# A change to a kernel

A Trainium2 kernel in Tile. Each change is traced through the code before it is run; then its result is given, and at the end why.

## The inputs

From the reference program:

~~~python
D_MODEL = 1024
BATCH = 1
SEQ = 128
DEPTH = 2
DEC_BATCH = 1
DEC_SEQ = 1024
PAST_LEN = 128
GRID_W = 64
MLA_HEADS = 8
Q_LORA = 256
KV_LORA = 128
QK_NOPE = 64
QK_ROPE = 32
V_HEAD = 64
QK_HEAD = QK_NOPE + QK_ROPE
MLA_W = MLA_HEADS * V_HEAD
CONV_W = 256
CONV_GROUPS = 4
RET_HEADS = 4
RET_DK = 64
RET_DV = 64
RET_W = RET_HEADS * RET_DV
RET_CHUNK = 128
MIX_W = MLA_W + CONV_W + RET_W
IN_COLS = Q_LORA + KV_LORA + QK_ROPE + 3 * CONV_W + 2 * RET_HEADS * RET_DK + 2 * RET_W
FFN_HIDDEN = ((8 * D_MODEL // 3 + 255) // 256) * 256
Q_BLOCK = 128
ROPE_THETA = 10000.0
EPS = 1e-6
kernel_name = "hybrid_mla_conv_retention_dit_step"
_drawn_inputs = setup_inputs
def setup_inputs(seed: int = 0) -> dict:
    key = jax.random.key(seed)
    ks = jax.random.split(key, 25)
    f32 = jnp.float32
    def nrm(k, shape, scale=1.0):
        return jax.random.normal(k, shape, f32) * scale
    def gain(k, shape):
        return 1.0 + 0.05 * jax.random.normal(k, shape, f32)
    p = 1.0 - jnp.power(2.0, -5.0 - jnp.arange(RET_HEADS, dtype=f32))
    decay_logit = jnp.log(p) - jnp.log1p(-p)
    return {
        "x_prompt": nrm(ks[0], (BATCH, SEQ, D_MODEL)),
        "x_sample": nrm(ks[1], (DEC_BATCH, DEC_SEQ, D_MODEL)),
        "cache_ckv": nrm(ks[2], (DEC_BATCH, DEPTH, PAST_LEN, KV_LORA)),
        "cache_kpe": nrm(ks[3], (DEC_BATCH, DEPTH, PAST_LEN, QK_ROPE)),
        "state_ret": nrm(ks[4], (DEC_BATCH, DEPTH, 2, RET_HEADS, RET_DK, RET_DV), 0.1),
        "c": nrm(ks[5], (DEC_BATCH, D_MODEL)),
        "c_ctx": nrm(ks[6], (D_MODEL,)),
        "ada_w": nrm(ks[7], (DEPTH, D_MODEL, 6 * D_MODEL), 0.3 * D_MODEL ** -0.5),
        "ada_b": nrm(ks[8], (DEPTH, 6 * D_MODEL), 0.01),
        "norm1_g": gain(ks[9], (DEPTH, D_MODEL)),
        "norm2_g": gain(ks[10], (DEPTH, D_MODEL)),
        "w_in": nrm(ks[11], (DEPTH, D_MODEL, IN_COLS), D_MODEL ** -0.5),
        "q_norm_g": gain(ks[12], (DEPTH, Q_LORA)),
        "kv_norm_g": gain(ks[13], (DEPTH, KV_LORA)),
        "w_q_up": nrm(ks[14], (DEPTH, Q_LORA, MLA_HEADS * QK_HEAD), Q_LORA ** -0.5),
        "w_kv_up": nrm(ks[15], (DEPTH, KV_LORA, MLA_HEADS * (QK_NOPE + V_HEAD)), KV_LORA ** -0.5),
        "q_head_norm_g": gain(ks[16], (DEPTH, QK_HEAD)),
        "k_head_norm_g": gain(ks[17], (DEPTH, QK_HEAD)),
        "conv_w": nrm(ks[18], (DEPTH, 3, CONV_W), 3 ** -0.5),
        "ret_decay_fwd": decay_logit[None, :] + nrm(ks[19], (DEPTH, RET_HEADS), 0.1),
        "ret_decay_bwd": decay_logit[None, :] + nrm(ks[20], (DEPTH, RET_HEADS), 0.1),
        "w_o": nrm(ks[21], (DEPTH, MIX_W, D_MODEL), MIX_W ** -0.5),
        "w_ffn_gate": nrm(ks[22], (DEPTH, D_MODEL, FFN_HIDDEN), D_MODEL ** -0.5),
        "w_ffn_up": nrm(ks[23], (DEPTH, D_MODEL, FFN_HIDDEN), D_MODEL ** -0.5),
        "w_ffn_down": nrm(ks[24], (DEPTH, FFN_HIDDEN, D_MODEL), FFN_HIDDEN ** -0.5),
    }
def setup_inputs(seed=0):
    import zlib
    import numpy as np
    out = dict(_drawn_inputs(seed))
    spreads = {}
    factors = {'cache_ckv': 8.0,
     'cache_kpe': 8.0,
     'state_ret': 8.0,
     'norm2_g': 4.689,
     'q_norm_g': 8.0,
     'q_head_norm_g': 8.0,
     'k_head_norm_g': 8.0}
    for name, (base, spread) in spreads.items():
        noise = np.random.default_rng([zlib.crc32(name.encode()), seed]).standard_normal(out[name].shape)
        drawn = base * np.exp(spread * noise) if base else spread * noise
        out[name] = __import__('jax').numpy.asarray(drawn.astype(out[name].dtype))
    for name, factor in factors.items():
        out[name] = (out[name] * factor).astype(out[name].dtype)
    return out
~~~

## The kernel

This version passes the check below. Parts that the changes do not touch are left out, as marked.

~~~python
from contextlib import ExitStack
import concourse.bass as bass
import concourse.tile as tile
from concourse import mybir
from concourse._compat import with_exitstack
F32 = mybir.dt.float32
F32R = mybir.dt.float32r
AF = mybir.ActivationFunctionType
ALU = mybir.AluOpType
AX = mybir.AxisListType
P = 128
L = 2
KD = 8
T = 1152
CH = 384
ORDER = (1, 2, 0)
HW = 288
HORDER = (1, 0)
NTT = 9
# ... lines 20 to 25 stand in the diff
IN_FM = ["rk0", "rk1", "rq0", "rq1", "rg0", "rg1", "q0", "q1", "kv",
         "gc0", "xi0", "gb0", "gc1", "xi1", "gb1"]
MAGIC = 0x5F3759DF
CT, CM, CB, RX = 0.7, 1.4, 0.7, 0.5
RA, RB, LEAD, GAP = 1.3, 0.7, 14, 5
def segs(c):
    if c == 0:
        return [(0, 128, 0), (128, 384, 1)]
    return [(c * CH, (c + 1) * CH, 1)]
def span(c):
    return (c * CH, CH) if isinstance(c, int) else c
def subs(w):
    return [min(o, w - P) for o in range(0, w, P)]
COLS = [[[(0, 64, 0, 0), (128, 352, 64, 1)], [(64, 128, 0, 0), (352, 576, 64, 1)]],
        [[(576, 864, 0, 1)], [(864, 1152, 0, 1)]]]
NSP = [[(0, 352), (352, 224)], [(576, 288), (864, 288)]]
class Net:
    def __init__(self, ctx, tc, a, o):
        self.tc, self.nc, self.a, self.o = tc, tc.nc, a, o
        pool = lambda n, **k: ctx.enter_context(tc.tile_pool(name=n, **k))
# ... lines 46 to 52 stand in the diff
        self.n = 0
        self.after = None
        self.fin = None
        self.ready = []
    def _nm(self, s):
        self.n += 1
        return f"{s}_{self.n}"
    def S(self, name, shape=(P, T), dt=F32):
        return self.sp.tile(list(shape), dt, tag="S", name=self._nm(name))
    def Tt(self, name, shape=(P, CH), dt=F32):
        return self.tp.tile(list(shape), dt, tag="T", name=self._nm(name))
    def sm(self, name, shape, dt=F32, bufs=2):
        return self.mp.tile(list(shape), dt, tag=name, name=self._nm(name), bufs=bufs)
    def C(self, name, shape, dt=F32):
        return self.cp.tile(list(shape), dt, tag=name, name=self._nm(name))
    def mm(self, shape=(P, CH)):
        return self.pm.tile(list(shape), F32, tag="mm", name=self._nm("mm"))
    def ax(self, shape=(P, 512)):
        return self.px.tile(list(shape), F32, tag="ax", name=self._nm("ax"))
    def order(self):
        q = []
# ... lines 74 to 86 stand in the diff
        a = self.a
        k, l = key[0], key[1]
        if k == "in":
            return a["w_in_fm"][l, key[2]], 1024
        if k == "woa":
# ... lines 92 to 109 stand in the diff
        for i in shape[1:]:
            n *= i
        names = "abc"[:len(shape) - 1]
        t = self.W()[:, :n]
        return t.rearrange(f"p ({' '.join(names)}) -> p {' '.join(names)}", **dict(zip(names[1:], shape[2:])))
# ... lines 115 to 142 stand in the diff
        with self.tc.issue_after(self.after):
            return self.nc.sync.dma_start(out=dst, in_=src)
    def W(self, dt=F32):
        return self.wp.tile([P, 1024], dt, tag="W", name=self._nm("W"), bufs=NW)
    def hilo(self, raw, hi, lo):
        self.nc.scalar.copy(hi, raw)
        self.nc.gpsimd.tensor_tensor(lo, raw, hi.bitcast(F32), op=ALU.subtract)
        return hi, lo
    def get(self, key, ahead=1):
        while not self.ready or (len(self.ready) <= ahead and self.qpos < len(self.queue)):
            self.prep_next()
        k, got = self.ready.pop(0)
        assert k == key, (k, key)
        return got
    def mm3(self, ps, terms, first=True, last=True):
        n = len(terms)
        for i, (wh, wl, xh, xl) in enumerate(terms):
            self.nc.tensor.matmul(ps, wh, xh, start=first and i == 0, stop=False)
            self.nc.tensor.matmul(ps, wh, xl, start=False, stop=False)
            self.nc.tensor.matmul(ps, wl, xh, start=False, stop=last and i == n - 1)
    def rsq(self, ms, shape):
        V = self.nc.vector
        y, t = self.sm("rsy", shape), self.sm("rst", shape)
        yi = y.bitcast(mybir.dt.int32)
        V.tensor_scalar(yi, ms.bitcast(mybir.dt.int32), 1, None, ALU.logical_shift_right)
        V.tensor_scalar(yi, yi, -1, MAGIC, ALU.mult, ALU.add)
        for _ in range(3):
            V.tensor_tensor(t, y, y, op=ALU.mult)
            V.scalar_tensor_tensor(t, t, -0.5, ms, ALU.mult, ALU.mult)
            V.scalar_tensor_tensor(y, t, 1.5, y, ALU.add, ALU.mult)
        return y
    def rms_cols(self, sqs, inv, heads=1):
        pc = self.ax((P, 3, heads))
        if heads == 1:
            for i, sq in enumerate(sqs):
                self.rms_sum(pc, sq, i == 0, i == len(sqs) - 1)
        else:
            for j in range(3):
                for i, sq in enumerate(sqs):
                    self.nc.tensor.matmul(pc[:, j, :], sq[:, j * P:(j + 1) * P], self.bsel,
                                          start=(i == 0), stop=(i == len(sqs) - 1))
        return self.rms_bcast(pc, inv)
    def rms_sum(self, pc, sq, first, last, t0=0):
        pc = pc.rearrange("p a b -> p (a b)")
        ss = subs(sq.shape[1])
        for j, o in enumerate(ss):
            self.nc.tensor.matmul(pc, sq[:, o:o + P], self.unit[:, t0 + j, :pc.shape[1]],
                                  start=first and j == 0, stop=last and j == len(ss) - 1)
    def rms_bcast(self, pc, inv):
        return self.rms_rows(self.rms_rsq(pc, inv), pc.shape[2])
    def rms_rsq(self, pc, inv):
        n = pc.shape[1] * pc.shape[2]
        ms = self.sm("rsm", (P, n))
        self.nc.vector.tensor_scalar(ms, pc.rearrange("p a b -> p (a b)"), inv, EPS, ALU.mult, ALU.add)
        return self.rsq(ms, (P, n))
    def rms_rows(self, y, heads=1, width=CH):
        nc = self.nc
        R = self.ax()[:, :width]
        if heads == 1:
            for j, o in enumerate(subs(width)):
                nc.tensor.matmul(R[:, o:o + P], y[:, j:j + 1].to_broadcast([P, P]), self.ident,
                                 start=True, stop=True)
            return R
        w = P // heads
        for j in range(3):
            for e in range(heads):
                i = j * heads + e
                nc.tensor.matmul(R[e * w:(e + 1) * w, j * P:(j + 1) * P], y[:, i:i + 1].to_broadcast([P, w]),
                                 self.ident, start=True, stop=True)
        return R
# ... lines 213 to 218 left out
        self.unit = self.C("unit", (P, 9, 9))
# ... lines 220 to 240 left out
    def ada_work(self, l, gs, slots=False):
        nc = self.nc
        for g in gs:
            ps = self.ax()
            for k in range(KD):
                ws = []
# ... lines 247 to 268 left out
        o, _ = VEC["sel"]
# ... lines 270 to 282 left out
    def ada_half(self, e, ks):
        nc = self.nc
        ws = []
# ... lines 286 to 289 left out
        self.after = i.ins
        return ws
    def ada_half_mm(self, ps, ws, ks=range(KD)):
# ... lines 293 to 297 left out
    def ada_half_cols(self, e, ps):
# ... lines 299 to 301 left out
        o, _ = VEC["sel2"]
# ... lines 303 to 307 left out
        hs = slice(4 * e, 4 * e + 4)
# ... lines 309 to 313 left out
    def tick(self, n=1):
        for _ in range(n):
            next(self.side, None)
    def norm_alloc(self, n=KD):
        hi = [self.S("hh", dt=F32R) for _ in range(n)]
        lo = [self.S("hl", dt=F32R) for _ in range(n)]
# ... lines 320 to 322 left out
        for _ in self.norm_sq_steps(x, c, out, engs):
            pass
        return out[0]
    def norm_sq_steps(self, x, c, out, engs=None):
        nc = self.nc
        t0, w = span(c)
        s = slice(t0, t0 + w)
        sqs = []
        for k in range(KD):
            t = self.Tt("sq", (P, w))
            nc.scalar.activation(t, x[k][:, s], AF.Square)
            if k < 2:
                sqs.append(t)
            else:
                (engs or (nc.vector, nc.gpsimd))[k % 2].tensor_tensor(sqs[k % 2], sqs[k % 2], t, op=ALU.add)
            if k == KD - 1:
                nc.vector.tensor_tensor(sqs[0], sqs[0], sqs[1], op=ALU.add)
                out.append(sqs[0])
            yield
    def norm_sum(self, sq):
        pc = self.ax((P, len(subs(sq.shape[1])), 1))
        self.rms_sum(pc, sq, True, True)
        return pc
# ... lines 346 to 349 left out
    def norm_apply(self, *args):
        for _ in self.norm_apply_steps(*args):
            pass
    def norm_apply_steps(self, l, w, x, h, c, y, ks=range(KD)):
        nc = self.nc
        s = slice(c * CH, (c + 1) * CH)
        for k in ks:
            t = self.Tt("xn")
            lo = h[1][k]
            for t0, t1, i in segs(c):
                A, B = self.ab[l][:, w, k, i:i + 1], self.mod[l][:, 3 * w, k, i:i + 1]
                r = slice(t0 - c * CH, t1 - c * CH)
                d = slice(t0, t1)
                nc.vector.scalar_tensor_tensor(t[:, r], x[k][:, d], A, y[:, r], ALU.mult, ALU.mult)
                nc.scalar.activation(h[0][k][:, d], t[:, r], AF.Identity, bias=B)
                if k % 2:
                    nc.scalar.activation(t[:, r], t[:, r], AF.Identity, bias=B)
                else:
                    nc.vector.scalar_tensor_tensor(lo[:, d], t[:, r], B, h[0][k][:, d].bitcast(F32), ALU.add, ALU.subtract)
            if k % 2:
                nc.gpsimd.tensor_tensor(lo[:, s], t, h[0][k][:, s].bitcast(F32), op=ALU.subtract)
            yield
    def fm(self, w, x, nk, c, ps, k0=0, k1=None):
# ... lines 373 to 382 left out
        V = nc.vector
        V.tensor_scalar(A, x, -1.0, None, ALU.mult)
        V.tensor_tensor(A, A, x, op=ALU.max)
# ... lines 386 to 389 left out
        V.tensor_tensor(Cc, Cc, Dd, op=ALU.mult)
        for _ in range(3):
# ... lines 392 to 394 left out
        V.tensor_tensor(Cc, Cc, Dd, op=ALU.mult)
        V.tensor_tensor(Dd, Cc, Cc, op=ALU.mult)
# ... lines 397 to 400 left out
        V.tensor_tensor(E, E, Cc, op=ALU.mult)
# ... lines 402 to 423 left out
        o, _ = VEC["kidx"]
# ... lines 425 to 431 left out
    def retention(self, l, rq, rk, rv, rg, mix):
# ... lines 433 to 475 left out
        for c in range(3):
            n0 = max(3 * c, 1)
# ... lines 478 to 508 left out
            cs = slice(c * CH, (c + 1) * CH)
            for p in range(2):
                sq = self.Tt("rsq")
# ... lines 512 to 518 left out
    def in_start(self, l):
        nc, a = self.nc, self.a
        R = {}
        tw = R["tw"] = []
        for k0 in range(0, KD, 3):
            n = min(3, KD - k0)
            view = lambda t: t[:, :n * 288].rearrange("p (a b) -> p a b", a=n)
            raw, hi, lo = view(self.W()), view(self.W(F32R)), view(self.W(F32R))
            nc.sync.dma_start(out=raw, in_=a["w_in_tm"][l, :, k0:k0 + n, :])
            tw.append(self.hilo(raw, hi, lo))
        kpe = R["kpe"] = self.sm("kpe", (P, 10, 32), bufs=1)
        nc.sync.dma_start(out=kpe[:, 9, :], in_=a["kpe_ctx"][l])
        rvt = [self.S("rv", (P, 9, P)) for _ in range(2)]
        R["rvt"] = rvt
        R["rv"] = lambda n, h: rvt[h // 2][:, n, h % 2 * 64:h % 2 * 64 + 64]
        return R
# ... lines 535 to 561 left out
    def in_first(self, x, ya, R, load_x):
# ... lines 563 to 575 left out
        for n, ps in zip(tms, pt):
            self._tm(ps, h, sl(n), R["tw"], half[0])
        for _ in range(2):
            self.rk_tiles(0, R)
        pr = [self.ax()[:, :CH] for _ in range(2)]
        sb = self.norm_sq(x, b, [nc.vector] * 2)
        self.fm(R["wrk"][0], h, KD, a, pr[0], 0, 4)
        yb = self.rms_rsq(self.norm_sum(sb), 1.0 / 1024)
        self.fm(R["wrk"][1], h, KD, a, pr[1], 0, 4)
        yb = self.rms_rows(yb)
# ... lines 586 to 598 left out
        for n, ps in zip(tms, pt):
            self._tm(ps, h, sl(n), R["tw"], half[1])
            self.tm_out(R, n, ps)
        sc = self.norm_sq(x, c)
        head = lambda c, i: self.in_chunk(0, h, R, c, i)
# ... lines 604 to 612 left out
    def in_proj(self, l, h, R, ticks):
# ... lines 614 to 622 left out
        yc = {}
        for i in range(2, len(IN_FM)):
# ... lines 625 to 639 left out
            for c in range(3):
                cs = slice(c * CH, (c + 1) * CH)
# ... lines 642 to 696 left out
    def _tm(self, ps, h, s, tw, ks=range(KD)):
# ... lines 698 to 703 left out
    def conv_u(self, gc, u, ps, c):
        cs = slice(c * CH, (c + 1) * CH)
# ... lines 706 to 708 left out
        o, _ = VEC["conv"]
# ... lines 710 to 715 left out
        self.nc.scalar.activation(hi, ps, AF.Copy, scale=g)
        self.nc.vector.scalar_tensor_tensor(lo, ps, g, hi.bitcast(F32), ALU.mult, ALU.subtract)
    def lat_sum(self, ps, pc, first, last, t0, more=None):
        sq = self.Tt("lsq")
# ... lines 720 to 723 left out
    def kv_scale(self, l, R, pc):
# ... lines 725 to 731 left out
        y2 = R["kvs2"] = self.sm("kvs2", (P, 10), bufs=1)
        nc.vector.tensor_tensor(y2, ys, ys, op=ALU.mult)
# ... lines 734 to 738 left out
    def mla_tables(self, l, R):
        nc, a = self.nc, self.a
        raw = self.Tt("cctx", (P, P))
# ... lines 742 to 744 left out
        nc.vector.tensor_tensor(cl, raw, ch.bitcast(F32), op=ALU.subtract)
        R["cctx"] = (ch, cl)
        cs = self.Tt("cossin", (P, 2, 8, 16))
        nc.sync.dma_start(out=cs, in_=a["rope"])
        o, _ = VEC["grope"]
# ... lines 750 to 762 left out
        nc.vector.reduce_sum(sk, t, axis=AX.X)
# ... lines 764 to 784 left out
    def pair_weights(self, l, p, R):
        if ("w", p) not in R:
            raw = self.W()[:, :640]
# ... lines 788 to 791 left out
    def pair_prep(self, l, p, R):
# ... lines 793 to 803 left out
        ssq = self.sm("ssq", (P, 4, 10))
# ... lines 805 to 810 left out
        for t in range(10):
# ... lines 812 to 831 left out
            sq = self.Tt("sqj", (P, 2, 96))
# ... lines 833 to 838 left out
        V = nc.vector
# ... lines 840 to 846 left out
        for b in range(2):
            self.rope(q[b][:, :, :, 64:96], R["rtab"][:, :, 4 * b:4 * b + 4])
            t0, n = 1 + 4 * b, 4 + b
# ... lines 850 to 863 left out
        nc, V = self.nc, self.nc.vector
        pr, prv, r = R["pr", p]
        at = self.attn_tile(p, R)
# ... lines 867 to 879 left out
        ps = self.ax((P, 2, P))
# ... lines 881 to 883 left out
        V.reduce_max(m, ps, axis=AX.X)
# ... lines 885 to 905 left out
        o, _ = VEC["ghead"]
# ... lines 907 to 913 left out
        for src, hi, lo, g, nt in ((k, kh, kl, gk, 9), (q, qh, ql, gq, 8)):
# ... lines 915 to 935 left out
        nc.vector.reduce_max(mn, mx, axis=AX.X)
# ... lines 937 to 939 left out
        o, _ = VEC["eye8"]
# ... lines 941 to 992 left out
        at = self.attn_tile(h // 2, R)
        b = 64 * (h % 2)
        pd = self.ax()
        for qc in range(2):
# ... lines 997 to 1003 left out
        for qc in range(2):
# ... lines 1005 to 1009 left out
    def attention(self, l, R, x):
# ... lines 1011 to 1031 left out
        hs, ps = heads(), pairs()
# ... lines 1033 to 1056 left out
        for _ in ps:
            pass
    def mix_load(self, mix, js, A):
        for j in js:
            while mix[j] is None:
                yield
            raw = self.S("mr")
            self.nc.sync.dma_start(out=raw, in_=mix[j])
            hi, lo = self.S("mh", dt=F32R), self.S("ml", dt=F32R)
            for c in range(3):
                s = slice(c * CH, (c + 1) * CH)
                self.nc.scalar.copy(hi[:, s], raw[:, s])
                self.nc.vector.tensor_tensor(lo[:, s], raw[:, s], hi[:, s].bitcast(F32), op=ALU.subtract)
            A[0].append(hi)
            A[1].append(lo)
            yield
    def resid(self, x, m, ps, l, j, c):
        for t0, t1, i in segs(c):
            self.nc.vector.scalar_tensor_tensor(
                x[m][:, t0:t1], ps[:, t0 - c * CH:t1 - c * CH], self.mod[l][:, j, m, i:i + 1], x[m][:, t0:t1],
                ALU.mult, ALU.add)
    def w_o(self, l, R, x):
        A = R["A"]
        for m in range(KD):
            w = self.get(("woa", l, m))
            for c in range(3):
                ps = self.mm()
                self.fm(w, A, 6, c, ps)
                self.resid(x, m, ps, l, 2, c)
                self.finish()
        last = []
        for t in (R["attn", 2], R["attn", 3]):
            hi, lo = self.S("mh", dt=F32R), self.S("ml", dt=F32R)
            for c in range(3):
                s = slice(c * CH, (c + 1) * CH)
                self.nc.scalar.copy(hi[:, s], t[:, s])
                self.nc.vector.tensor_tensor(lo[:, s], t[:, s], hi[:, s].bitcast(F32), op=ALU.subtract)
            last.append((hi, lo))
        ws = [self.get(("wob", l, j), ahead=0) for j in range(2)]
        return lambda H: self.rows_tail(l, 2, x, H, [(ws, lambda jj, c, H: tuple(
            t[:, H * 2 * HW + c * HW:H * 2 * HW + (c + 1) * HW] for t in last[jj]))], False)
    def resid_half(self, x, m, ps, l, j, H, c, paired):
        if paired:
            cols = COLS[H][c]
        else:
            a = 2 * HW * H + HW * c
            cols = [(0, P, 0, 0), (P, HW, P, 1)] if a == 0 else [(a, a + HW, 0, 1)]
        for t0, t1, p0, i in cols:
            self.nc.vector.scalar_tensor_tensor(
                x[m][:, t0:t1], ps[:, p0:p0 + t1 - t0], self.mod[l][:, j, m, i:i + 1], x[m][:, t0:t1],
                ALU.mult, ALU.add)
    def rows_tail(self, l, j, x, H, groups, paired, out=None):
        for gi, (ws, act) in enumerate(groups):
            for m in range(KD):
                d = slice(m * P, (m + 1) * P)
                for c in range(2):
                    ps = self.mm((P, HW))
                    terms = []
                    for jj, w in enumerate(ws):
                        xh, xl = act(jj, c, H)
                        terms.append((w[0][:, d], w[1][:, d], xh, xl))
                    self.mm3(ps, terms)
                    self.resid_half(x, m, ps, l, j, H, c, paired)
                if out is not None and gi == len(groups) - 1:
                    s = slice(2 * HW * H, 2 * HW * (H + 1))
                    self.nc.sync.dma_start(out=out[:, m, s], in_=x[m][:, s])
# ... lines 1123 to 1156 stand in the diff
            yield
    def half_rsq(self, H, sqs):
        out = []
        for n, sq in enumerate(sqs):
            y = self.rms_rsq(self.norm_sum(sq), 1.0 / 1024)
            k = self.sm(f"yh{H}{n}", (P, 3), bufs=1)
            self.nc.vector.tensor_copy(k[:, :y.shape[1]], y)
            out.append(k)
        return out
    def half_apply(self, l, x, H, ys, h):
        nc = self.nc
        R = [self.rms_rows(y, 1, w) for y, (_, w) in zip(ys, NSP[H])]
        ab, mod = self.ab[l][:, 1], self.mod[l][:, 3]
        for kp in range(4):
            b = self.S("hb", (P, 4, HW))
            for e in range(2):
                k = kp + 4 * e
                for c in range(2):
                    for t0, t1, p0, i in COLS[H][c]:
                        n = 0 if t1 <= NSP[H][1][0] else 1
                        o = t0 - NSP[H][n][0]
                        nc.vector.scalar_tensor_tensor(b[:, (1 - c, 2 + c)[e], p0:p0 + t1 - t0], x[k][:, t0:t1],
                                                       ab[:, k, i:i + 1], R[n][:, o:o + t1 - t0], ALU.mult, ALU.mult)
                v = b[:, 2 * e:2 * e + 2]
                for lo, hi, i in ((0, 64, 0), (64, HW, 1)) if H == 0 else ((0, HW, 1),):
                    nc.scalar.activation(v[:, :, lo:hi], v[:, :, lo:hi], AF.Identity, bias=mod[:, k, i:i + 1])
            t = self.S("ht", (P, 4, HW))
            B12, B11, B21, B22 = (b[:, i] for i in range(4))
            V = nc.vector
            V.tensor_tensor(t[:, 0], B12, B11, op=ALU.subtract)
            V.tensor_tensor(t[:, 1], B22, t[:, 0], op=ALU.subtract)
            V.tensor_tensor(t[:, 2], B22, B12, op=ALU.subtract)
            V.tensor_tensor(t[:, 3], B21, t[:, 1], op=ALU.subtract)
            th, tl = self.hilo(t, self.S("hth", (P, 4, HW), F32R), self.S("htl", (P, 4, HW), F32R))
            if kp % 2 == 0:
                X, Y, Z = (self.S(n, (P, 4, HW), F32R) for n in ("hx", "hy", "hz"))
# ... lines 1193 to 1197 left out
            for i0, i1, hi, lo in cuts:
                nc.scalar.copy(hi, b[:, i0:i1])
                V.tensor_tensor(lo, b[:, i0:i1], hi.bitcast(F32), op=ALU.subtract)
            ops = {f"T{i + 1}": (th[:, i], tl[:, i]) for i in range(4)}
            for n, (xh, ih), (xl, il) in zip(("B11", "B21", "B22"), bh, bl):
                ops[n] = (xh[:, ih], xl[:, il])
            h.append(ops)
            yield
    def gate_up(self, W, h, first=False):
# ... lines 1207 to 1213 stand in the diff
        def p7(ps):
            add(t7, u2, ps)
            add(c22, t5, ps)
        todo = [("A11", "B11", p1), ("A12", "B21", lambda ps: add(c11, m1, ps)), ("S2", "T2", lambda ps: add(u2, m1, ps)),
                ("S1", "T1", lambda ps: add(t5, u2, ps)), ("S3", "T3", p7), ("S4", "B22", lambda ps: add(c12, t5, ps)),
                ("A22", "T4", lambda ps: add(c21, t7, ps))]
        n = 4 if first else 1
        for i0 in [0] + list(range(n, 7)):
            some = todo[i0:i0 + (n if i0 == 0 else 1)]
            ps = [(self.mm if (i0 + i) % 2 else self.ax)((P, HW)) for i in range(len(some))]
            for k in range(4):
                d = slice(k * P, (k + 1) * P)
                for p, (a, b, _) in zip(ps, some):
# ... lines 1227 to 1268 stand in the diff
        for _ in ga:
# ... lines 1270 to 1297 stand in the diff
        self.consts()
        self.ada_start()
        x = [self.S("x") for _ in range(KD)]
        def load_x(c):
            s = slice(c * CH, (c + 1) * CH)
            for k in range(KD):
                self.load(x[k][:, s], a["xT"][:, k, s])
        load_x(ORDER[0])
        self.side = iter(())
        y = self.norm_scale(self.norm_sq(x, ORDER[0]))
        ya = self.S("ya", (P, CH))
        nc.scalar.copy(ya, y)
        w0 = self.ada_half(0, range(4))
        self.R = self.in_start(0)
# ... lines 1312 to 1315 left out
        tail = None
        spill = a["xT"]
        for l in range(L):
            if l == 0:
                self.side = self.ada_work(0, (1, 2))
            else:
                for _ in self.side:
                    pass
            R = self.R
            R["rk"] = []
            if l == 0:
                h = self.in_first(x, ya, R, load_x)
            else:
                h = self.norm_alloc()
                self.boundary(tail, l, x, h, lambda c, i: self.in_chunk(l, h, R, c, i))
                spill = self.tc.dram_tile([P, KD, T], F32, name="xspill")
                for k in range(KD):
                    nc.sync.dma_start(out=spill[:, k, :], in_=x[k])
            self.after = None
            self.in_proj(l, h, R, 2 if l == 0 else 0)
            for _ in self.side:
                pass
            self.attention(l, R, x)
# ... lines 1339 to 1345 stand in the diff
      ("conv", 6, L), ("decay", 8, L), ("ada_b", 48, L), ("cond", 16, 1), ("sel", 8, 1), ("sel2", 4, 1), ("kidx", 2, 1), ("eye8", 8, 1)]
VEC, _o = {}, 0
for _n, _c, _k in _W:
    VEC[_n] = (_o, _c)
    _o += _c * _k
NVEC = _o
@with_exitstack
def trunk(ctx: ExitStack, tc: tile.TileContext, a, o):
    Net(ctx, tc, a, o).run()
def host_arrays(i):
    import numpy as np
    g = {k: np.asarray(v) for k, v in i.items()}
    out = {}
    def cont(x):
        return np.ascontiguousarray(x)
    def ktiles(w):
        return w.reshape(w.shape[0] // P, P, w.shape[1]).transpose(1, 0, 2)
    xs = np.concatenate([g["x_prompt"][0], g["x_sample"][0]], axis=0)
    out["xT"] = cont(xs.T.reshape(KD, P, T).transpose(1, 0, 2))
    perm = np.concatenate([np.arange(0, 8), np.arange(16, 24), np.arange(8, 16), np.arange(24, 32)])
# ... lines 1366 to 1368 left out
    out["w_in_fm"] = cont(np.stack([np.stack([ktiles(w[l][:, off[n]:off[n] + P]).reshape(P, KD * P) for n in IN_FM])
                                    for l in range(L)]))
    tmc = np.concatenate([384 + perm, np.arange(1696, 1952)])
    out["w_in_tm"] = cont(np.stack([ktiles(w[l][:, tmc]) for l in range(L)]))
    hperm = np.concatenate([np.arange(64), 64 + perm])
    qkv = []
    for l in range(L):
        row = []
        for p in range(4):
            cq = np.concatenate([(2 * p + j) * 96 + hperm for j in range(2)])
            ck = np.concatenate([(2 * p + j) * 128 + np.arange(64) for j in range(2)]
                                + [(2 * p + j) * 128 + 64 + np.arange(64) for j in range(2)])
            row.append(np.concatenate([ktiles(g["w_q_up"][l][:, cq]).reshape(P, 384), g["w_kv_up"][l][:, ck]], axis=1))
        qkv.append(np.stack(row))
    out["w_qkv"] = cont(np.stack(qkv))
    rows = np.concatenate([np.arange(512, 768), np.arange(768, 1024), np.arange(0, 256)])
    out["w_oa"] = cont(np.stack([np.stack([ktiles(g["w_o"][l][rows][:, m * P:(m + 1) * P]).reshape(P, 6 * P)
                                           for m in range(KD)]) for l in range(L)]))
    out["w_ob"] = cont(g["w_o"][:, 256:512, :].reshape(L, 2, P, 1024))
    for n in ("gate", "up"):
# ... lines 1389 to 1395 stand in the diff
    out["state_ret"] = cont(g["state_ret"][0].transpose(0, 1, 3, 2, 4))
    f32 = np.float32
    cols = []
    def cl(x, n):
        cols.append(x.reshape(L * n, P).T)
    cl(g["norm1_g"], 8)
    cl(g["norm2_g"], 8)
    cl(g["q_norm_g"], 2)
    cl(g["kv_norm_g"], 1)
    gh = np.ones((P, L, 2), f32)
    gh[0:64, :, 0] = g["q_head_norm_g"][:, 0:64].T
    gh[0:64, :, 1] = g["k_head_norm_g"][:, 0:64].T
    cols.append(gh.reshape(P, L * 2))
    gr = np.stack([g["q_head_norm_g"][:, 64 + perm], g["k_head_norm_g"][:, 64 + perm]], axis=1)
    cols.append(np.broadcast_to(gr.reshape(1, L * 64), (P, L * 64)))
    cols.append(g["conv_w"].reshape(L, 3, 2, P).transpose(3, 0, 1, 2).reshape(P, L * 6))
    dec = np.stack([g["ret_decay_fwd"], g["ret_decay_bwd"]], axis=1)
    cols.append(np.broadcast_to(dec.reshape(1, L * 8), (P, L * 8)))
    cols.append(g["ada_b"].reshape(L * 48, P).T)
    cols.append(np.stack([g["c_ctx"], g["c"][0]]).reshape(2, KD, P).transpose(2, 1, 0).reshape(P, 16))
    sel = np.zeros((P, 8), f32)
    for j in range(8):
        sel[32 * (j // 2) + j % 2, j] = 1.0
    cols.append(sel)
    cols.append(sel[:, 0:4] + sel[:, 4:8])
    idx = np.arange(P, dtype=f32)
    cols.append(np.stack([127 - idx, idx], axis=1))
    eye = np.zeros((P, 8), f32)
    eye[:8] = np.eye(8, dtype=f32)
    cols.append(eye)
    out["vecs"] = cont(np.concatenate(cols, axis=1))
    out["ident"] = np.eye(P, dtype=f32)
    kk, qq = idx[:, None], idx[None, :]
    out["ret_tab"] = cont(np.stack([np.abs(qq - kk), (qq >= kk).astype(f32), (kk >= qq).astype(f32),
                                    np.broadcast_to(qq + 1, (P, P)), np.broadcast_to(128 - qq, (P, P))],
                                   axis=1).astype(f32))
    pos = np.arange(1024)
    freqs = np.power(f32(10000.0), -np.arange(0, 16, 2, dtype=f32) / f32(16))
    ang = np.concatenate([(pos // 64).astype(f32)[:, None] * freqs, (pos % 64).astype(f32)[:, None] * freqs], axis=1)
    ang = ang.reshape(8, P, 16).transpose(1, 0, 2)
    out["rope"] = cont(np.stack([np.cos(ang), np.sin(ang)], axis=1).astype(f32))
    return out
_OUTS = {"yT": (P, KD, T), "ckv": (L, P, P), "kpe": (L, P, 32), "state": (L, P, 4, 64)}
def kernel(**inputs):
# ... lines 1440 to 1442 left out
    from concourse.bass_utils import run_bass_kernel_spmd as _run
# ... lines 1444 to 1455 left out
    inv = _np.concatenate([_np.arange(0, 8), _np.arange(16, 24), _np.arange(8, 16), _np.arange(24, 32)])
# ... lines 1457 to 1461 left out
~~~

## The check

Each version is built for the chip and then run in the instruction-level simulator with its race detector on. The run must end, and the outputs must be finite and agree with the reference within bounds. A version can fail by a data race, a semaphore race, a deadlock, NaN or inf, wrong values, a read of memory that it has not written, or a refusal by the build. The simulator fills memory that was never written with NaN and refuses most reads of bytes that still belong to an earlier tile. Tile gives a tile its slot at its first write; tiles of one tag take their slots in the order in which the code first writes them, while other ready work may be reordered; a deadlock over slots is found when the kernel is built. The race detector takes semaphore waits and drains, with what follows from them, as order. Queue order serves between TensorE's matmuls and transposes, except in the row-tile case below; on another engine it does not order a compute instruction's write after an earlier compute instruction's read, whatever the distance. It also counts as data races, when nothing orders them, two engines on one PSUM bank and 32-partition quadrant, reads included; two matmuls from different row tiles of one tiling mode into one bank and quadrant; and two Pool instructions in which different Q7 cores both read or both write the same 16 partitions, the cores being counted from each operand's start partition. A wait on an engine's compute instruction covers its earlier compute instructions. Most reads of SBUF or PSUM bytes last written under another tensor's name are refused, padding included.

## Change 1, to the kernel above

~~~diff
--- before.py
+++ after.py
@@ -20,6 +20,8 @@
 NH = 8
 HID = 22
 NP = HID // 2
+DOWN = ((2, 3, 4, 5, 6), (7, 8, 9, 10, 11), (12, 13, 14, 15), (16, 17, 18, 19, 20), (21, 0, 1))
+CORD = (2, 1, 0)
 EPS = 1e-6
 SCALE = 96.0 ** -0.5
 NS, NW = 32, 12
@@ -46,7 +48,7 @@
         self.cp = pool("const", bufs=1)
         self.sp = pool("slots", bufs=NS)
         self.wp = pool("weights", bufs=2)
-        self.tp = pool("temps", bufs=9)
+        self.tp = pool("temps", bufs=8)
         self.mp = pool("small", bufs=2)
         self.pm = pool("ps_mm", bufs=3, space=bass.MemoryType.PSUM)
         self.px = pool("ps_ax", bufs=5, space=bass.MemoryType.PSUM)
@@ -74,13 +76,7 @@
         for l in range(L):
             q += [("in", l, i) for i in range(len(IN_FM))]
             q += [("woa", l, m) for m in range(8)] + [("wob", l, j) for j in range(2)]
-            for H in HORDER:
-                for p in range(NP):
-                    q += [("unit", l, H, "gate", p)]
-                    if 0 < p < NP - 1:
-                        q += [("dn", l, H, p - 1)]
-                    q += [("unit", l, H, "up", p)]
-                q += [("dn", l, H, NP - 2), ("dn", l, H, NP - 1)]
+            q += [("dn", l, g, m) for g in list(range(len(DOWN))) + [len(DOWN) - 1] for m in range(KD)]
         self.queue = q
         self.qpos = 0
     def wsrc(self, key):
@@ -92,18 +88,17 @@
             return a["w_oa"][l, key[2]], 768
         if k == "wob":
             return a["w_ob"][l, key[2]], 1024
+        if k == "dn":
+            n = len(DOWN[key[2]]) * P
+            c = sum(map(len, DOWN[:key[2]])) * KD * P + key[3] * n
+            return a["w_down"][l, :, c:c + n], n
         raise KeyError(key)
     def prep_next(self):
         if self.qpos >= len(self.queue):
             return
         key = self.queue[self.qpos]
         self.qpos += 1
-        if key[0] == "unit":
-            got = self.prep_unit(key[1], key[3], key[4])
-        elif key[0] == "dn":
-            got = [self.split(self.a["w_down"][key[1], 2 * key[3] + j], 1024) for j in range(2)]
-        else:
-            got = self.split(*self.wsrc(key))
+        got = self.split(*self.wsrc(key))
         self.ready.append((key, got))
     def Wv(self, shape):
         n = 1
@@ -115,28 +110,38 @@
     def split(self, src, n):
         raw = self.W()[:, :n]
         self.load(raw, src)
+        if n <= 512:
+            w = self.W(F32R)
+            return self.hilo(raw, w[:, :n], w[:, 512:512 + n])
         return self.hilo(raw, self.W(F32R)[:, :n], self.W(F32R)[:, :n])
-    def prep_unit(self, l, name, p):
+    def prep_unit(self, l, name, p, W):
         V = self.nc.vector
-        r1, r2 = (self.S("raw", (P, 1024)) for _ in range(2))
-        for j, r in enumerate((r1, r2)):
-            self.load(r, self.a["w_" + name][l, 2 * p + j])
-        a, b = slice(0, 512), slice(512, 1024)
-        s1, s2, s3, s4 = (self.Tt("ws", (P, 512)) for _ in range(4))
-        V.tensor_tensor(s1, r2[:, a], r2[:, b], op=ALU.add)
-        V.tensor_tensor(s2, s1, r1[:, a], op=ALU.subtract)
-        V.tensor_tensor(s3, r1[:, a], r2[:, a], op=ALU.subtract)
-        V.tensor_tensor(s4, r1[:, b], s2, op=ALU.subtract)
-        W = {}
-        hi, lo = self.hilo(r1, self.W(F32R), self.W(F32R))
-        W["A11"], W["A12"] = (hi[:, a], lo[:, a]), (hi[:, b], lo[:, b])
-        for n1, n2, x1, x2 in (("S1", "S2", s1, s2), ("S3", "S4", s3, s4)):
-            hi, lo = self.W(F32R), self.W(F32R)
-            W[n2] = self.hilo(x2, hi[:, b], lo[:, b])
-            W[n1] = self.hilo(x1, hi[:, a], lo[:, a])
-        w = self.W(F32R)
-        W["A22"] = self.hilo(r2[:, b], w[:, a], w[:, b])
-        return W
+        t = lambda: self.Tt("r", (P, 512))
+        a1, b1, a2, b2, s = (t() for _ in range(5))
+        for j, r in enumerate(((a1, b1), (a2, b2))):
+            for i in range(2):
+                self.load(r[i], self.a["w_" + name][l, 2 * p + j][:, 512 * i:512 * i + 512])
+        def op(n, raw):
+            w = self.W(F32R)
+            W[n] = self.hilo(raw, w[:, 0:512], w[:, 512:1024])
+        op("A11", a1)
+        yield
+        op("A12", b1)
+        yield
+        V.tensor_tensor(s, a2, b2, op=ALU.add)
+        op("S1", s)
+        yield
+        V.tensor_tensor(a2, a1, a2, op=ALU.subtract)
+        V.tensor_tensor(s, s, a1, op=ALU.subtract)
+        op("S2", s)
+        yield
+        op("S3", a2)
+        yield
+        V.tensor_tensor(b1, b1, s, op=ALU.subtract)
+        op("S4", b1)
+        yield
+        op("A22", b2)
+        yield
     def load(self, dst, src):
         if self.after is None:
             return self.nc.sync.dma_start(out=dst, in_=src)
@@ -1123,34 +1128,40 @@
                 yield
     def boundary(self, tail, l, x, h, head):
         inv = 1.0 / 1024
-        y2 = self.y2
-        n2 = self.norm_apply_steps(l, 0, x, h, 2, self.rms_rows(y2))
-        sb, sc = [], []
-        qb, qc = self.norm_sq_steps(x, 1, sb), self.norm_sq_steps(x, 0, sc)
-        for i, _ in enumerate(tail):
-            if i % 2:
-                next(n2, None)
-            if i >= KD:
-                next(qb, None)
-                next(qc, None)
-        for _ in n2:
+        a, b, c = CORD
+        sa, sb, sc = [], [], []
+        qa, qb, qc = (self.norm_sq_steps(x, i, o) for i, o in ((a, sa), (b, sb), (c, sc)))
+        na = iter(())
+        for i, m in tail:
+            if i == a:
+                next(qa)
+                continue
+            next(qb)
+            next(qc)
+            if m == 0:
+                y = self.rms_rsq(self.norm_sum(sa[0]), inv)
+            elif m == 1:
+                na = self.norm_apply_steps(l, 0, x, h, a, self.rms_rows(y))
+            else:
+                next(na)
+        for _ in na:
             pass
-        y1 = self.rms_rsq(self.norm_sum(sb[0]), inv)
-        head(2, 0)
-        y1 = self.rms_rows(y1)
-        head(2, 1)
-        self.norm_apply(l, 0, x, h, 1, y1)
-        head(2, 2)
-        y0 = self.rms_rsq(self.norm_sum(sc[0]), inv)
-        head(2, 3)
-        y0 = self.rms_rows(y0)
-        head(1, 0)
-        head(1, 1)
-        self.norm_apply(l, 0, x, h, 0, y0)
-        head(1, 2)
-        head(1, 3)
+        yb = self.rms_rsq(self.norm_sum(sb[0]), inv)
+        head(a, 0)
+        yb = self.rms_rows(yb)
+        head(a, 1)
+        self.norm_apply(l, 0, x, h, b, yb)
+        head(a, 2)
+        yc = self.rms_rsq(self.norm_sum(sc[0]), inv)
+        head(a, 3)
+        yc = self.rms_rows(yc)
+        head(b, 0)
+        head(b, 1)
+        self.norm_apply(l, 0, x, h, c, yc)
+        head(b, 2)
+        head(b, 3)
         for i in range(4):
-            head(0, i)
+            head(c, i)
     def half_sq(self, x, H, out):
         g = [self.norm_sq_steps(x, s, out) for s in NSP[H]]
         for _ in zip(*g):
@@ -1207,7 +1218,8 @@
         nc, V = self.nc, self.nc.vector
         out = self.S("gu", (P, 4, HW))
         c11, c12, c21, c22 = (out[:, i] for i in range(4))
-        m1, u2, t5, t7 = (self.Tt("u", (P, HW)) for _ in range(4))
+        u = [self.Tt("u", (P, 2, HW)) for _ in range(2)]
+        m1, u2, t5, t7 = (u[i // 2][:, i % 2] for i in range(4))
         add = lambda o, x, ps: V.tensor_tensor(o, x, ps, op=ALU.add)
         def p1(ps):
             nc.scalar.copy(m1, ps)
@@ -1227,42 +1239,113 @@
                     self.mm3(p, [(W[a][0][:, d], W[a][1][:, d], *h[k][b])], k == 0, k == 3)
             for p, (_, _, done) in zip(ps, some):
                 done(p)
-            self.tick()
-        return out
-    def mixer_half(self, l, x, H, h, out=None):
-        gs = {}
-        def group(p, ahead=1):
-            ws = self.get(("dn", l, H, p), ahead)
-            gh, gl = gs.pop(p)
-            return ws, lambda jj, c, H: (gh[:, 2 * jj + c], gl[:, 2 * jj + c])
-        for p in range(NP):
-            g = self.gate_up(self.get(("unit", l, H, "gate", p)), h, p == 0)
-            self.nc.scalar.activation(g, g, AF.Silu)
-            if 0 < p < NP - 1:
-                for _ in self.rows_tail(l, 5, x, H, [group(p - 1)], True):
+            for _ in some:
+                yield None
+        yield out
+    def hidden(self, l, hs, units, prep, beside, gd):
+        nc = self.nc
+        prods = [(u, n) for u in range(len(units)) for n in ("gate", "up")]
+        g = {}
+        for i, (u, n) in enumerate(prods):
+            p, halves = units[u]
+            W, nxt = prep[i][0], prep[i + 1][1] if i + 1 < len(prods) else iter(())
+            side = beside.get(u, iter(()))
+            t = 0
+            for _ in prep[i][1]:
+                pass
+            for H in halves:
+                for o in self.gate_up(W, hs[H], i == 0):
+                    if o is not None:
+                        break
+                    t += 1
+                    if t % len(halves) == 0:
+                        next(nxt, None)
+                    if t % 3 == 0 or u:
+                        next(side, None)
+                if n == "gate":
+                    nc.scalar.activation(o, o, AF.Silu)
+                    g[H] = o
+                    continue
+                v = g.pop(H)
+                for jj in range(2):
+                    s = slice(2 * jj, 2 * jj + 2)
+                    nc.vector.tensor_tensor(v[:, s], v[:, s], o[:, s], op=ALU.mult)
+                if p not in gd:
+                    gd[p] = self.tc.dram_tile([P, 2, T], F32, name=self._nm("gd"))
+                if H == 0:
+                    w = v.rearrange("p (j c) n -> p j c n", j=2)
+                    for t0, n0, p0 in ((0, 64, 0), (128, 224, 64)):
+                        for jj in range(2):
+                            d = gd[p][:, jj, t0:t0 + 2 * n0].rearrange("p (c n) -> p c n", c=2)
+                            nc.sync.dma_start(out=d, in_=w[:, jj, :, p0:p0 + n0])
+                else:
+                    nc.sync.dma_start(out=gd[p][:, :, 576:1152], in_=v.rearrange("p (j c) n -> p j (c n)", j=2))
+            if n == "up":
+                for _ in side:
                     pass
-            u = self.gate_up(self.get(("unit", l, H, "up", p)), h)
-            self.nc.vector.tensor_tensor(g, g, u, op=ALU.mult)
-            gs[p] = hi, lo = [self.S("gs", (P, 4, HW), F32R) for _ in range(2)]
-            self.nc.scalar.copy(hi, g)
-            self.nc.vector.tensor_tensor(lo, g, hi.bitcast(F32), op=ALU.subtract)
+            if i == len(prods) - 2:
+                self.prep_next()
+    def g_load(self, gd, tiles, out, chunks):
+        nc = self.nc
+        for t in tiles:
+            raw = self.S("gr")
+            nc.sync.dma_start(out=raw, in_=gd[t // 2][:, t % 2, :])
+            hi, lo = self.S("gh", dt=F32R), self.S("gl", dt=F32R)
+            out.append((hi, lo))
+            for s in [slice(c * CH, (c + 1) * CH) for c in chunks] or [slice(0, T)]:
+                nc.scalar.copy(hi[:, s], raw[:, s])
+                nc.vector.tensor_tensor(lo[:, s], raw[:, s], hi[:, s].bitcast(F32), op=ALU.subtract)
+            yield
+    def down(self, l, x, gd, first, out):
+        g = first
+        for gi in range(len(DOWN) - 1):
+            nxt = []
+            ld = self.g_load(gd, DOWN[gi + 1], nxt, ())
+            for m in range(KD):
+                w = self.get(("dn", l, gi, m), ahead=2)
+                for c in range(3):
+                    self.down_mm(l, x, w, g, m, c)
+                    self.tick(2)
+                next(ld, None)
+            for _ in ld:
+                pass
+            g = nxt
         def tail():
-            for p in (NP - 2, NP - 1):
-                yield from self.rows_tail(l, 5, x, H, [group(p)], True, out if p == NP - 1 else None)
+            for cs in (CORD[:1], CORD[1:]):
+                for m in range(KD):
+                    w = self.get(("dn", l, len(DOWN) - 1, m), ahead=1 if cs[0] == CORD[0] or m < KD - 2 else 0)
+                    for c in cs:
+                        self.down_mm(l, x, w, g, m, c)
+                        if out is not None:
+                            s = slice(c * CH, (c + 1) * CH)
+                            self.nc.sync.dma_start(out=out[:, m, s], in_=x[m][:, s])
+                    yield cs[0], m
         return tail()
+    def down_mm(self, l, x, w, g, m, c):
+        ps = self.mm()
+        s = slice(c * CH, (c + 1) * CH)
+        self.mm3(ps, [(w[0][:, j * P:(j + 1) * P], w[1][:, j * P:(j + 1) * P], hi[:, s], lo[:, s])
+                      for j, (hi, lo) in enumerate(g)])
+        self.resid(x, m, ps, l, 5, c)
     def mixer(self, l, x, o_tail):
         a, b = HORDER
-        out = self.o["yT"] if l == L - 1 else None
         sa, sb = [], []
         for _ in zip(o_tail(a), self.half_sq(x, a, sa)):
             pass
-        ha, hb = [], []
+        hs = {a: [], b: []}
         qb = self.half_sq(x, b, sb)
+        units = [(0, (a,))] + [(p, (a, b)) for p in range(1, NP)] + [(0, (b,))]
+        prep = []
+        for p, _ in units:
+            for n in ("gate", "up"):
+                W = {}
+                prep.append((W, self.prep_unit(l, n, p, W)))
         for m, _ in enumerate(o_tail(b)):
+            next(prep[0][1], None)
             if m == 1:
                 ya = self.half_rsq(a, sa)
             if m == 2:
-                ga = self.half_apply(l, x, a, ya, ha)
+                ga = self.half_apply(l, x, a, ya, hs[a])
             if m > 2:
                 next(ga, None)
             next(qb)
@@ -1270,28 +1353,20 @@
             pass
         for _ in qb:
             pass
+        yb = self.half_rsq(b, sb)
+        xd = self.tc.dram_tile([P, KD, T], F32, name=self._nm("xmid"))
+        for k in range(KD):
+            self.nc.sync.dma_start(out=xd[:, k, :], in_=x[k])
+        gd = {}
+        first = []
+        ld = self.g_load(gd, DOWN[0], first, CORD)
+        self.hidden(l, hs, units, prep, {0: self.half_apply(l, x, b, yb, hs[b]), len(units) - 1: ld}, gd)
+        x = [self.S("x") for _ in range(KD)]
+        for k in range(KD):
+            self.nc.sync.dma_start(out=x[k], in_=xd[:, k, :])
         if l + 1 < L:
             self.side = self.ada_work(l + 1, range(3))
-        yb = self.half_rsq(b, sb)
-        tail = self.mixer_half(l, x, a, ha, out)
-        gb = self.half_apply(l, x, b, yb, hb)
-        sq = []
-        q2 = self.norm_sq_steps(x, 2, sq) if l + 1 < L else iter(())
-        for i, _ in enumerate(tail):
-            if i % 4 == 0:
-                next(gb)
-            if i >= KD:
-                next(q2, None)
-        for _ in gb:
-            pass
-        if l + 1 < L:
-            y = self.rms_rsq(self.norm_sum(sq[0]), 1.0 / 1024)
-            self.y2 = self.sm("y2", (P, 3), bufs=1)
-            self.nc.vector.tensor_copy(self.y2, y)
-        tail = self.mixer_half(l, x, b, hb, out)
-        if l + 1 < L:
-            self.R = self.in_start(l + 1)
-        return tail
+        return x, self.down(l, x, gd, first, self.o["yT"] if l == L - 1 else None)
     def run(self):
         nc, a = self.nc, self.a
         self.order()
@@ -1339,7 +1414,9 @@
             x = [self.S("x") for _ in range(KD)]
             for k in range(KD):
                 nc.sync.dma_start(out=x[k], in_=spill[:, k, :])
-            tail = self.mixer(l, x, self.w_o(l, R, x))
+            x, tail = self.mixer(l, x, self.w_o(l, R, x))
+            if l + 1 < L:
+                self.R = self.in_start(l + 1)
         for _ in tail:
             pass
 _W = [("norm1", 8, L), ("norm2", 8, L), ("q_norm", 2, L), ("kv_norm", 1, L), ("ghead", 2, L), ("grope", 64, L),
@@ -1389,7 +1466,8 @@
         w = g["w_ffn_" + n]
         out["w_" + n] = cont(np.stack([np.stack([ktiles(w[l][:, t * P:(t + 1) * P]).reshape(P, KD * P)
                                                  for t in range(HID)]) for l in range(L)]))
-    out["w_down"] = cont(g["w_ffn_down"].reshape(L, HID, P, 1024))
+    wd = g["w_ffn_down"].reshape(L, HID, P, KD, P)
+    out["w_down"] = cont(np.concatenate([wd[:, list(t)].transpose(0, 2, 3, 1, 4).reshape(L, P, -1) for t in DOWN], axis=2))
     out["ada_w"] = cont(g["ada_w"].reshape(L, KD, P, 3, 4, 512).transpose(0, 3, 1, 2, 4, 5))
     out["ckv_ctx"] = cont(g["cache_ckv"][0].transpose(0, 2, 1))
     out["kpe_ctx"] = cont(g["cache_kpe"][0][:, :, perm])
~~~

### Trace

1. The diff, hunk by hunk.
 - Constants: `DOWN`, five groups covering 22 tiles, and `CORD`.
 - Pool `temps`: `bufs=9` becomes `bufs=8`, for tag "T".
 - `order`, `wsrc`, `prep_next`: "unit" leaves the weight queue, and "dn" becomes one entry per (group, m).
 - `split`: puts hi and lo in one "W" tile when n <= 512. `prep_unit` becomes a generator with five "T" tiles of (P, 512) and seven "W" tiles.
 - `boundary`: rewritten over three chunks with `CORD`.
 - `gate_up`: `u` becomes two "T" tiles of (P, 2, HW), and the function becomes a generator.
 - `mixer_half` is replaced by `hidden`, `g_load`, `down` and `down_mm`, with DRAM tiles `gd`.
 - `mixer`: steps `prep[0]` inside the second `o_tail`, spills x to `xd` and reloads it. `run` and `host_arrays` follow.

2. Space of tag "T". The largest tile was (P, 512), 2048 B, nine times: 18432 B. It is now (P, 2, 288), 2304 B, eight times: 18432 B. The totals are equal, so the pool does not grow.

3. Queue keys. `order` gives groups 0, 1, 2, 3, 4, 4, eight m each. `hidden` calls `prep_next` once, which prepares ("dn", l, 0, 0). `down` gets groups 0 to 3 and `tail` gets group 4 twice. The lengths 5, 5, 4, 5, 3 sum to 22, and `wsrc` starts at `sum(map(len, DOWN[:key[2]])) * KD * P`, which matches the concatenation by `for t in DOWN`. The assertion in `get` holds.

4. "W" slots in `hidden`, of 12. One product holds 7. Is 7 + 7 needed at once? With two halves, `nxt` steps at t = 2, 4, ..., 14, one tile a step. After t = 6 there are 7 + 3 = 10. At t = 8 the second half has finished A11: 6 + 4 = 10. At t = 10: 4 + 5 = 9. At t = 14: 0 + 7. During `o_tail(b)` the two "wob" pairs hold 4, and `prep[0]` adds up to 7, making 11. This fits.

5. "S" slots in unit 0, of 32. `hs[a]` holds 14: `hth` and `htl` for four kp, and three of X, Y, Z for two pairs. At kp 0: x 8 + 14 + 1 gate output + 7 new = 30. At kp 2: x 4, hs[a] 14, hs[b] 7, gate and up outputs 2, total 27. `b` makes 28, and its reads release x[2] and x[6], giving 26. `t`, th and tl bring 29, `t` leaves (28), and X, Y, Z bring 31. `b` leaves (30). At kp 3: `b` makes 31, x[3] and x[7] leave (29), then `t`, th and tl make 32. It closes with nothing spare, each release depending on earlier work.

6. "S" later. Units 1 to 10 hold 28 for h, plus up to four gate or up outputs, 32. Once a half's gate and up outputs are both held, they are released by the multiply and the store to `gd`, neither needing a later "S" tile. In `boundary`: x 8, g 6, `rvt` 2, h 16, total 32. This also fits.

7. `gd` and `xd`. `g_load` reads `gd[t // 2][:, t % 2, :]`. For H == 0 the stores cover columns 0:128 and 128:576, and for H == 1 576:1152, so all 1152 are written. DOWN[0] is tiles 2 to 6, from units 1 to 3, done before the last unit. Tiles 0 and 1 come last in DOWN, after unit 0 has both halves. No unwritten read is found.

8. "T" slots in `mixer`'s second `o_tail` loop. The call `next(prep[0][1], None)` now stands in the loop beside `next(qb)`, and both draw on tag "T", eight slots. Are there enough? Entering the loop, `half_sq(x, a, sa)` has left one accumulated square per span of `NSP[1]`, appended by `out.append(sqs[0])`: 2 tiles, read by `half_rsq(a, sa)` at m == 1.

9. Trip m = 0. The first step of `prep_unit` runs all four loads, `self.load(r[i], ...)`, writing a1, b1, a2, b2, then `op("A11", a1)`. Held: 2 + 4 = 6. Then `next(qb)` advances both generators of `half_sq(x, b, sb)` through `zip(*g)`. At k = 0 each writes `t = self.Tt("sq", (P, w))` and keeps it with `sqs.append(t)`. Held: 8.

10. Trip m = 1. `op("A12", b1)` needs no "T" slot. `half_rsq(a, sa)` sums `sa` into PSUM and releases its 2 tiles: 6 held. `next(qb)` at k = 1 writes and keeps two more: 8 held. The eight are a1, b1, a2, b2 and four squares.

11. Trip m = 2. `V.tensor_tensor(s, a2, b2, op=ALU.add)` is the first write of `s`, a ninth tile. Can one of the eight be released first? a1 is still read by `V.tensor_tensor(a2, a1, a2, ...)` and `V.tensor_tensor(s, s, a1, ...)`, the second of which needs `s`. b1 is read by `V.tensor_tensor(b1, b1, s, ...)`, which needs `s`. a2 and b2 are read by the write of `s` itself. None can leave.

12. The four squares: `sqs[0]` and `sqs[1]` of each span take additions for k = 2 to 7, and `sqs[1]` is last read at `k == KD - 1`. Each of those additions reads a fresh `t`, first written after `s` in code order. Tiles of one tag are first written in that order, and even out of order `t` would find no free slot. So neither chain can move.

13. Could the schedule avoid this by writing `s` earlier? In code order the k = 0 and k = 1 squares precede `s`, so all four hold slots first. `half_sq` takes no `engs` and gives no other tag. `Tt` passes no `bufs`, so the pool's `bufs=8` is the count. In the old code `prep_unit` ran in one go with four `ws` tiles and its raws in "S", so no partly consumed set stood beside partly summed squares.

14. Is the loop certain to reach m = 2? `o_tail(b)` is `rows_tail` with one group, which yields once per m, eight times. The loop belongs to layer 0's mixer on every run. The cycle is in slots alone and depends on no timing.

15. `hidden`, briefly: five `r` tiles plus two `u` make 7. The next half's `u[0]` takes the eighth, and its `u[1]` waits for a `u` of the half before, whose readers are already issued. No second cycle is found there.

16. Weighing. Space, queue order, "W", "S" and DRAM coverage all close. The "T" pool does not: at m = 2, four half-used raw weight tiles and four partial sums fill eight slots, and each group's release needs a ninth tile. This is met while Tile assigns slots, before anything runs, on every schedule. The forecast is a slot deadlock found by the build.

Verdict before the run: it deadlocks (chance of passing: 6 in 100).

### Result

The version deadlocked.

~~~text
DeadlockException: Deadlock detected!
Tile ssq_3110_18991 (needed by I-18992, InstMemset from kernel.py::810) is waiting for a slot of tag 'ssq' of pool 'small' (bufs=2); all of that tag's slots are held by ssq_2839_17468, ssq_2973_18384.
Tile r_1294_6902 (needed by I-6997, InstTensorTensor from kernel.py::131) is waiting for a slot of tag 'T' of pool 'temps' (bufs=8); all of that tag's slots are held by r_1290_6898, r_1291_6899, r_1292_6900, r_1293_6901, sq_1296_6910, sq_1297_6912, sq_1311_6976, sq_1312_6978.
If the tiles on a line above must be live at the same time, raise bufs= for their tag or give some of them another tag.
  line 1530, in kernel: with _tile.TileContext(nc) as tc:
~~~

## Trying a fix

Steps 8 to 13 found this fault. `r_1290` to `r_1293` are a1, b1, a2, b2; `sq_1296`, `sq_1297`, `sq_1311`, `sq_1312` are the partial squares; `r_1294` is `s`, refused at line 131. The later `ssq` wait likely follows from it. Preparation must start after the squares end.

~~~diff
--- before.py
+++ after.py
@@ -1342,5 +1342,4 @@
                 prep.append((W, self.prep_unit(l, n, p, W)))
         for m, _ in enumerate(o_tail(b)):
-            next(prep[0][1], None)
             if m == 1:
                 ya = self.half_rsq(a, sa)
~~~

`hidden` already drains `prep[0][1]` before its first product, and by then `half_rsq(b, sb)` has read the last squares, so five `r` tiles take five of eight T slots. Later products hold five `r` and two `u` tiles. No pool grows. The S pool still reaches 32 of 32 in unit 0, and the new DRAM round trips and layer 1 boundary have not been reached in a run, so a hidden second fault is the main risk. Chance of passing: 72 in 100.

The patched version passed the check.

The run confirms that without `next(prep[0][1], None)` no slot deadlock is left and the check passes, though the patched version was not run on a chip. This cures the fault and gives up the written overlap of the first unit's preparation with the second `o_tail`. "Preparation must start after the squares end" is too strong: with a2 and b2 loaded later, a1, b1, four partial squares and two fresh ones make eight.

## Why change 1 failed

The deciding rule comes from the check's description: first writes of one tag keep code order, so the four squares coded before `s` take their slots before it, and a square coded after `s` cannot pass it. Before the change, the preparation ran whole inside `get`, with four "T" sums and its raw tiles in "S", under nine slots, and the second `o_tail` loop took only squares from "T".

On a chip. The build stops while the instructions are being ordered, so no program exists and nothing reaches a chip.

The trace in hindsight. The forecast was right, and steps 9 to 13 decided it; the count of 6, 8, 6, 8 holds. Step 9 rests on the end of `half_sq`: the diff prints its `zip` loop and the kernel listing the `yield` that follows. The trace did not foresee the `ssq` line. The failing build stopped before it could test the slot sums of steps 4 to 6 and 15. The patched version built and passed, which shows that its slots suffice but not that each sum is exact.

To carry over. When two generators that draw on one pool tag are stepped alternately, add up the half-finished tiles of both at each trip, and check that the next first write, in code order, finds a free slot or one whose remaining uses need neither that tile nor a tile of that tag written later.
